# A change to a kernel

A Trainium2 kernel in Tile for eight cores. Each change is traced through the code before it is run; then its result is given, and at the end why.

## The inputs

From the reference program:

~~~python
D_MODEL = 1024
BATCH = 1
SEQ = 512
DEPTH = 1
CHUNK = 64
MIX_WIDTH = D_MODEL
A_HEADS = 8
A_KV_HEADS = 2
A_HEAD_DIM = 64
A_WIDTH = A_HEADS * A_HEAD_DIM
WINDOW = 128
WINDOW_CHUNKS = max(1, round(WINDOW / CHUNK))
B_HEADS = 4
B_KEY_DIM = 128
B_VAL_DIM = 128
B_WIDTH = B_HEADS * B_VAL_DIM
ROPE_BASE = 10000.0
GN_EPS = 1e-5
REL_BUCKETS = 32
REL_MAX_DIST = 128
N_GROUPS = 4
EXPERTS_PER_GROUP = 4
N_EXPERTS = N_GROUPS * EXPERTS_PER_GROUP
TOP_K_IN_GROUP = 2
D_EXPERT = 512
RMS_EPS = 1e-6
IN_SPLITS = [A_WIDTH, A_KV_HEADS * A_HEAD_DIM, A_KV_HEADS * A_HEAD_DIM,
             B_HEADS * B_KEY_DIM, B_HEADS * B_KEY_DIM, B_WIDTH, B_WIDTH]
IN_COLS = sum(IN_SPLITS)
kernel_name = "hymba_swa_sink_retention_hier_moe"
_drawn_inputs = setup_float32
def setup_float32(seed: int = 0) -> dict:
    key = jax.random.key(0)
    ks = jax.random.split(key, 17)
    f = jnp.float32
    nrm = lambda k, shape, s: jax.random.normal(k, shape, f) * s
    return {
        "x": nrm(ks[0], (BATCH, SEQ, D_MODEL), 1.0),
        "norm1_g": 1.0 + nrm(ks[1], (DEPTH, D_MODEL), 0.01),
        "w_in": nrm(ks[2], (DEPTH, D_MODEL, IN_COLS), D_MODEL ** -0.5),
        "attn_sinks": nrm(ks[3], (DEPTH, A_HEADS), 0.5),
        "rel_bias": nrm(ks[4], (REL_BUCKETS, A_HEADS), 0.5),
        "ret_gn_g": 1.0 + nrm(ks[5], (DEPTH, B_WIDTH), 0.01),
        "w_out": nrm(ks[6], (DEPTH, MIX_WIDTH, D_MODEL), MIX_WIDTH ** -0.5),
        "norm2_g": 1.0 + nrm(ks[7], (DEPTH, D_MODEL), 0.01),
        "router_group_w": nrm(ks[8], (DEPTH, D_MODEL, N_GROUPS), D_MODEL ** -0.5),
        "router_group_b": nrm(ks[9], (DEPTH, N_GROUPS), 0.01),
        "router_expert_w": nrm(ks[10], (DEPTH, D_MODEL, N_EXPERTS), D_MODEL ** -0.5),
        "router_expert_b": nrm(ks[11], (DEPTH, N_EXPERTS), 0.01),
        "w_gate": nrm(ks[12], (DEPTH, N_EXPERTS, D_MODEL, D_EXPERT), D_MODEL ** -0.5),
        "w_up": nrm(ks[13], (DEPTH, N_EXPERTS, D_MODEL, D_EXPERT), D_MODEL ** -0.5),
        "w_down": nrm(ks[14], (DEPTH, N_EXPERTS, D_EXPERT, D_MODEL), D_EXPERT ** -0.5),
        "final_norm_g": 1.0 + nrm(ks[15], (D_MODEL,), 0.01),
    }
def setup_float32(seed=0):
    import zlib
    import numpy as np
    out = dict(_drawn_inputs(seed))
    spreads = {}
    factors = {'norm1_g': 3.044,
     'attn_sinks': 64.0,
     'ret_gn_g': 5.344,
     'norm2_g': 4.455,
     'router_group_b': 36.768,
     'router_expert_b': 16.765,
     'final_norm_g': 32.846}
    for name, (base, spread) in spreads.items():
        noise = np.random.default_rng([zlib.crc32(name.encode()), seed]).standard_normal(out[name].shape)
        drawn = base * np.exp(spread * noise) if base else spread * noise
        out[name] = __import__('jax').numpy.asarray(drawn.astype(out[name].dtype))
    for name, factor in factors.items():
        out[name] = (out[name] * factor).astype(out[name].dtype)
    return out
def setup_inputs():
    return {k: jnp.asarray(v).astype(jnp.bfloat16) for k, v in setup_float32(0).items()}
~~~

## The kernel

This version passes the check below. Parts that the changes do not touch are left out, as marked.

~~~python
import math
import numpy as np
from concourse import mybir
import concourse.bass as bass
F32 = mybir.dt.float32
BF = mybir.dt.bfloat16
I32 = mybir.dt.int32
ALU = mybir.AluOpType
ACT = mybir.ActivationFunctionType
AX = mybir.AxisListType
CORES = ("core_a", "core_b", "hbm")
CAP = 96
G8 = [list(range(8))]
def input_shard_spec():
    return {
        "w_gate": (None, CORES, None, None),
        "w_up": (None, CORES, None, None),
        "w_down": (None, CORES, None, None),
    }
def _bucket(rel):
    n = np.abs(rel)
    large = 8 + (
        np.log(np.maximum(n, 1).astype(np.float32) / np.float32(8))
        / np.float32(math.log(16))
        * np.float32(8)
    ).astype(np.int32)
    large = np.minimum(large, 15)
    return np.where(rel > 0, 16, 0) + np.where(n < 8, n, large)
# ... lines 29 to 73 left out
    cb = np.zeros((128, 4 * 128 + 256), np.float32)
# ... lines 75 to 82 left out
def kernel(tc, ins, outs):
    nc = tc.nc
    pid = nc.partition_id()
    T = {k: nc.inline_tensor(v, name="tab_" + k) for k, v in _tables().items()}
    scr = nc.dram_tensor("bias_scratch", [8 * 319], BF, kind="Internal")
# ... lines 88 to 90 left out
    V, S, P, PE = nc.vector, nc.scalar, nc.gpsimd, nc.tensor
    from contextlib import ExitStack
    with ExitStack() as es:
        cp = es.enter_context(tc.sbuf_pool(name="cp", bufs=1))
        wp = es.enter_context(tc.sbuf_pool(name="wp", bufs=2))
        def T1(shape, dt, name, tag=None):
            return cp.tile(shape, dt, name=name, tag=tag or name)
        def after(inst, other, sync=False):
            kind = mybir.DependencyClass.Sync if sync else mybir.DependencyClass.NoSync
            name = other if isinstance(other, str) else other.ins.name
            tc.add_manual_dep(inst.ins, name, mybir.DependencyInfo(kind, mybir.DependencyReason.DATA), reason="order")
        half = pid % 2
        duo = pid // 2
        def pinned(eng):
            last = [None]
            class Pin:
                def __getattr__(self, op):
                    f = getattr(eng, op)
                    def call(*args, **kw):
                        inst = f(*args, **kw)
                        if last[0] is not None:
                            after(inst, last[0])
                        last[0] = inst
                        return inst
                    return call
            return Pin()
        PE, V, S, P = pinned(nc.tensor), pinned(nc.vector), pinned(nc.scalar), pinned(nc.gpsimd)
        ij = T1([128, 256], BF, "ij")
        xt = T1([128, 3, 1024], BF, "xt", "s0")
        g8 = T1([16, 128], BF, "g8")
        oh = T1([32, 319], BF, "oh")
        rb = T1([32, 8], BF, "rb")
        nc.sync.dma_start(out=xt[:, 1, :], in_=x[bass.ds(256 * half, 128), :])
        nc.sync.dma_start(out=xt[0:64, 0, :], in_=x[bass.ds(192 * half, 64), :])
        nc.scalar.dma_start(out=rb[:], in_=ins["rel_bias"][:, :])
        nc.scalar.dma_start(out=oh[:], in_=T["onehot"][:, :])
        nc.scalar.dma_start(out=ij[:], in_=T["ij"][:, :])
        nc.scalar.dma_start(out=g8[0:8], in_=ins["norm1_g"][0].rearrange("(k p) -> k p", p=128))
        nc.scalar.dma_start(out=g8[8:16], in_=ins["norm2_g"][0].rearrange("(k p) -> k p", p=128))
        nc.sync.dma_start(out=xt[:, 2, :], in_=x[bass.ds(256 * half + 128, 128), :])
        win = T1([128, 8, 832], BF, "win", "s3")
        wv = w_in.rearrange("(k p) c -> p k c", p=128)
        def load_win(src, dst, n):
            return nc.sync.dma_start(out=win[:, :, dst : dst + n], in_=wv[:, :, bass.ds(src, n)])
        rot = T1([128, 2, 2, 256], F32, "rot")
        def load_rot(g):
            nc.sync.dma_start(
                out=rot[:, :, g, :], in_=T["rot"][bass.ds(pid, 1), :, :, g : g + 1, :].rearrange("o p t g c -> (o p) t (g c)")
            )
        load_win(1280 + 128 * duo, 0, 128)
# ... lines 141 to 150 left out
        ident = c32[:, 0:128]
# ... lines 152 to 155 left out
        dec = T1([128, 128], F32, "dec")
        nc.gpsimd.dma_start(out=dec[:], in_=T["dec"][bass.ds(duo, 1)].rearrange("o m n -> (o m) n"))
        gnb = T1([128, 128], BF, "gnb")
        nc.gpsimd.dma_start(out=gnb[:], in_=ins["ret_gn_g"][0:1, bass.ds(128 * duo, 128)].partition_broadcast(128))
        amask = T1([128, 2, 192], BF, "amask")
        nc.gpsimd.dma_start(out=amask[:], in_=T["amask"][bass.ds(half, 1)].rearrange("o p t c -> (o p) t c"))
        identb = ij[:, 0:128]
        mhalf = T1([128, 4], F32, "mhalf")
        V.memset(mhalf[:], -0.5)
        def rsqrt(o, i, eps):
            V.tensor_scalar(o, i, eps, None, ALU.add)
            return P.tensor_tensor(o, o, mhalf[0 : o.shape[0], 0 : o.shape[1]], ALU.pow)
        fp_ctx = tc.psum_pool(name="fp", bufs=4)
        fp = fp_ctx.__enter__()
        pj_ctx = tc.psum_pool(name="pjp", bufs=4)
        pjp = pj_ctx.__enter__()
        def PS(shape, name, dt=F32):
            return fp.tile(shape, dt, name=name, tag="a")
        def PJ(name):
            return pjp.tile([128, 512], F32, name=name, tag="pj")
        zt = T1([128, 512], BF, "zt")
        V.memset(zt[:], 0.0)
        ones = T1([128, 128], F32, "ones")
        P.memset(ones[:], 1.0)
        wps = PS([128, 512], "wps")
        def idle(n):
            for _ in range(n):
                PE.matmul(wps[:], lhsT=zt[:, 0:128], rhs=zt[:], start=True, stop=True)
        idle(5)
        g12 = T1([128, 16], F32, "g12")
        gps = PS([128, 16], "gps", BF)
        PE.transpose(gps[:], g8[:], identb[0:16, 0:16])
        V.tensor_scalar(g12[:], gps[:], 32.0, None, ALU.mult)
        idle(1)
        rbd = T1([32, 2], BF, "rbd")
        P.tensor_copy(rbd[:], rb[:, bass.ds(2 * duo, 2)])
        fps = PS([2, 319], "fps")
        PE.matmul(fps[:], lhsT=rbd[:], rhs=oh[:], start=True, stop=True)
        fsb = T1([2, 319], BF, "fsb")
        S.activation(fsb[:], fps[:], ACT.Copy, scale=8.0)
        hk = T1([128, 2, 192], BF, "hk")
        for h in range(2):
            f = fsb[h : h + 1, :]
            nc.gpsimd.dma_start(out=hk[:, h, :], in_=bass.AP(f.tensor, f.offset, [list(f.ap[0]), [1, 128], [1, 192]]))
        ssq = T1([128, 3], F32, "ssq")
        rs1 = T1([128, 3], F32, "rs1")
        g1, g2 = g12[:, 0:8], g12[:, 8:16]
        junk = wp.tile([128, 1024], BF, name="junk")
        V.scalar_tensor_tensor(junk[:], xt[:, 1, :], 1.0, xt[:, 1, :], ALU.mult, ALU.mult, accum_out=ssq[:, 1:2])
        junk = wp.tile([128, 1024], BF, name="junk")
        S.activation(junk[:], xt[:, 2, :], ACT.Square, accum_out=ssq[:, 2:3])
        xh = T1([128, 8, 320], BF, "xh", "s1")
        xl = T1([128, 8, 320], BF, "xl", "s2")
        toks = (slice(0, 64), slice(64, 192), slice(192, 320))
        pk = [PJ("pk0"), PJ("pk1")]
        def part(out, t, k, c0, c1):
            for n, src in enumerate((xh, xl)):
                PE.matmul(out, lhsT=src[:, k, toks[t]], rhs=win[:, k, c0:c1], start=k == 0 and n == 0, stop=k == 7 and n == 1)
        def proj(out, t, c0, c1):
            for k in range(8):
                part(out, t, k, c0, c1)
        def turned(k):
            tp = PS([128, 320], "tp")
            ks_ = slice(128 * k, 128 * k + 128)
            PE.matmul(tp[:, 64:192], lhsT=xt[:, 1, ks_], rhs=identb, start=True, stop=True)
            PE.matmul(tp[:, 0:64], lhsT=xt[0:64, 0, ks_], rhs=identb[0:64, 0:64], start=True, stop=True)
            PE.matmul(tp[:, 192:320], lhsT=xt[:, 2, ks_], rhs=identb, start=True, stop=True)
            S.activation(xh[:, k, :], tp[:], ACT.Copy, scale=g1[:, k : k + 1])
            V.scalar_tensor_tensor(xl[:, k, :], tp[:], g1[:, k : k + 1], xh[:, k, :], ALU.mult, ALU.subtract)
        for k in range(3):
            turned(k)
        rsqrt(rs1[:, 1:3], ssq[:, 1:3], 1024e-6)
        idle(2)
        for k in range(8):
            if k + 3 < 8:
                turned(k + 3)
            for t in range(2):
                part(pk[t][:, 0:128], t + 1, k, 0, 128)
        junk = wp.tile([128, 1024], BF, name="junk")
        S.activation(junk[0:64], xt[0:64, 0, :], ACT.Square, accum_out=ssq[0:64, 0:1])
        dg = T1([128, 320], F32, "dg")
        for t in range(2):
            P.tensor_scalar(dg[:, toks[t + 1]], identb, rs1[:, t + 1 : t + 2], None, ALU.mult)
        snd = T1([128, 2, 2, 128], F32, "snd")
        vt = T1([128, 2, 128], F32, "vt")
        rk = T1([128, 2, 128], F32, "rk")
# ... lines 242 to 247 left out
        def rotate(dst, src, r, tab):
            ta = wp.tile([128, 128], F32, name="ta")
            tb = wp.tile([128, 128], F32, name="tb")
            V.scalar_tensor_tensor(ta[:], src, r, tab[:, 0:128], ALU.mult, ALU.mult)
            V.scalar_tensor_tensor(tb[:, 0:64], src[:, 64:128], r, tab[:, 128:192], ALU.mult, ALU.mult)
            V.scalar_tensor_tensor(tb[:, 64:128], src[:, 0:64], r, tab[:, 192:256], ALU.mult, ALU.mult)
            V.tensor_tensor(dst, ta[:], tb[:], ALU.add)
        for t in range(2):
            r = rs1[:, t + 1 : t + 2]
            rotate(rk[:, t, :], pk[t][:, 0:128], r, rot[:, t, 0, :])
            pv = PJ("pv")
            proj(pv[:, 0:128], t + 1, 128, 256)
            S.activation(vt[:, t, :], pv[:, 0:128], ACT.Copy, scale=r)
        rsqrt(rs1[0:64, 0:1], ssq[0:64, 0:1], 1024e-6)
        P.tensor_scalar(dg[0:64, toks[0]], identb[0:64, 0:64], rs1[0:64, 0:1], None, ALU.mult)
        lst = PS([128, 128], "lst")
        for t in range(2):
            PE.matmul(lst[:], lhsT=rk[:, t, :], rhs=vt[:, t, :], start=t == 0, stop=t == 1)
        lsum = T1([128, 128], F32, "lsum")
        V.tensor_copy(lsum[:], lst[:])
        lst0 = PS([128, 128], "lst0")
        PE.matmul(lst0[:], lhsT=rk[:, 0, :], rhs=vt[:, 0, :], start=True, stop=True)
        l0g = T1([128, 128], F32, "l0g")
        S.activation(l0g[:], lst0[:], ACT.Copy, scale=col[:, 1:2])
        S.copy(win[:, :, 576:640], win[:, :, 512:576])
        rall = T1([128, 8, 128], F32, "rall", "s4")
        ag = tc.collective(replica_groups=G8, shared_outs=[rall[:]], sems=1)
        cc = ag.__enter__()
        inc = cc.remote_dma_broadcast_einops(rall[:], lsum[:], remote_sem=cc.sems[0], repeat="R p f -> S p R f")
        trig_state = cc.last_trigger.ins.name
        cc.wait_inc(cc.sems[0], inc, acquire=[rall[:]])
        ag.__exit__(None, None, None)
        after(load_gb, trig_state, True)
        for t in range(2):
            pq = PJ("pq")
            proj(pq[:, 0:128], t + 1, 256, 384)
            rotate(rq[:, t, :], pq[:, 0:128], rs1[:, t + 1 : t + 2], rot[:, t, 1, :])
        hm = T1([128, 2, 2, 192], BF, "hm")
        for t in range(2):
            P.tensor_tensor(hm[:, t], hk[:], amask[:, t, :].unsqueeze(1).to_broadcast([128, 2, 192]), ALU.add)
        nsink = T1([128, 2], F32, "nsink")
        P.tensor_scalar(nsink[:], sinkb[:], -1.0, None, ALU.mult)
        gn = T1([128, 128], F32, "gn")
        P.tensor_scalar(gn[:], gnb[:], 0.5, None, ALU.mult)
        rh = T1([128, 2], F32, "rh")
        P.tensor_scalar(rh[:], rs1[:, 1:3], 0.5, None, ALU.mult)
# ... lines 294 to 297 left out
        rr_ready = P.tensor_tensor(rr[:, 1, :], l0g[:], rr[:, 0, :], ALU.add)
        def to_T(dst, src):
            tt = PS([128, 128], "tt")
            PE.transpose(tt[:], src, ident)
            S.copy(dst, tt[:])
# ... lines 303 to 321 left out
        sds, zbs, sms, pts, vgs = [], [], [], [], []
        def att_scores(t):
            c = slice(128 * t, 128 * t + 128)
            sa = [PS([128, 192], f"sa{h}") for h in range(2)]
            for h in range(2):
                PE.matmul(sa[h][:], lhsT=ij[:, 128:256], rhs=hm[:, t, h], start=True, stop=False)
            for h in range(2):
                hp_ = slice(64 * h, 64 * h + 64)
                PE.matmul(sa[h][:], lhsT=aqT[hp_, c], rhs=akT[hp_, 128 * t : 128 * t + 192], start=False, stop=True)
            return sa
        def ret_scores(t):
            sp_ = PJ("sps")[:, 0:128]
            PE.matmul(sp_, lhsT=kT[:, t, :], rhs=qT[:, t, :], start=True, stop=True)
            sd = T1([128, 128], F32, f"sd{t}")
            V.tensor_tensor(sd[:], sp_, dec[:], ALU.mult)
            sds.append(sd)
        def softmax(t, sa):
            sm = T1([128, 16], F32, f"sm{t}")
            for h in range(2):
                V.tensor_reduce(sm[:, h : h + 1], sa[h][:], AX.X, ALU.max)
            V.scalar_tensor_tensor(sm[:, 2:4], sm[:, 0:2], -0.125, nsink[:], ALU.mult, ALU.min)
            for h in range(2):
                S.activation(ptl[t][:, h, 64:256], sa[h][:], ACT.Exp, bias=sm[:, 2 + h : 3 + h], scale=0.125, accum_out=sm[:, 4 + h : 5 + h])
            V.tensor_tensor(sm[:, 6:8], sm[:, 2:4], nsink[:], ALU.subtract)
            S.activation(sm[:, 8:10], sm[:, 6:8], ACT.Exp)
            sms.append(sm)
        def probs(t):
            k0 = 64 if t == 0 else 0
            kk = 128 - k0
            sm = sms[t]
            pT = PS([128, 2, 2, 128], "pT")
            for h in range(2):
                PE.transpose(pT[0:kk, 0, h, :], ptl[t][:, h, k0:128], ident)
                PE.transpose(pT[:, 1, h, :], ptl[t][:, h, 128:256], ident)
            pTs = T1([128, 2, 2, 128], F32, f"pTs{t}")
            S.copy(pTs[0:kk, 0], pT[0:kk, 0])
            V.tensor_copy(pTs[:, 1], pT[:, 1])
            V.tensor_tensor(sm[:, 10:12], sm[:, 4:6], sm[:, 8:10], ALU.add)
            V.reciprocal(sm[:, 12:14], sm[:, 10:12])
            pts.append(pTs)
        def val_gate(t):
            vg = PJ("vg")
            proj(vg[:, 0:192], t + 1, 640, 832)
            vgs.append(vg)
            V.tensor_scalar(va[:, t + 1, :], vg[:, 0:64], rs1[:, t + 1 : t + 2], None, ALU.mult)
        sts = []
        def ret_out(t):
            o_ps = PJ("ops")[:, 0:128]
            PE.matmul(o_ps, lhsT=sds[t][:], rhs=vt[:, t, :], start=True, stop=False)
            PE.matmul(o_ps, lhsT=qT[:, t, :], rhs=rr[:, t, :], start=False, stop=True)
            o_sb = T1([128, 128], F32, f"o{t}")
            S.copy(o_sb[:], o_ps)
            st = T1([128, 12], F32, f"st{t}")
            V.bn_stats(st[:, 0:6], o_ps)
            V.bn_aggr(st[:, 6:8], st[:, 0:6])
            rsqrt(st[:, 8:9], st[:, 7:8], 1e-5)
            sts.append((o_sb, st))
        def ret_norm(t):
            o_sb, st = sts[t]
            gr = T1([128, 128], F32, f"gr{t}")
            S.activation(gr[:], gn[:], ACT.Copy, scale=st[:, 8:9])
            zb = T1([128, 128], F32, f"zb{t}")
            V.scalar_tensor_tensor(zb[:], o_sb[:], st[:, 6:7], gr[:], ALU.subtract, ALU.mult)
            zbs.append(zb)
        def ret_gate(t):
            th = wp.tile([128, 128], F32, name="th")
            S.activation(th[:], vgs[t][:, 64:192], ACT.Tanh, scale=rh[:, t : t + 1])
            gt = wp.tile([128, 128], F32, name="gt")
            V.scalar_tensor_tensor(gt[:], vgs[t][:, 64:192], rs1[:, t + 1 : t + 2], zbs[t][:], ALU.mult, ALU.mult)
            V.scalar_tensor_tensor(snd[:, 1, t, :], th[:], 1.0, gt[:], ALU.add, ALU.mult)
        def att_out(t):
            ya = PS([128, 2, 64], "ya")
            kk = 128 if t else 64
            for h in range(2):
                PE.matmul(ya[:, h, :], lhsT=pts[t][0:kk, 0, h, :], rhs=va[0:kk, t, :], start=True, stop=False)
                PE.matmul(ya[:, h, :], lhsT=pts[t][:, 1, h, :], rhs=va[:, t + 1, :], start=False, stop=True)
            for h in range(2):
                S.activation(snd[:, 0, t, 64 * h : 64 * h + 64], ya[:, h, :], ACT.Copy, scale=sms[t][:, 12 + h : 13 + h])
        ret_scores(0)
        ret_scores(1)
        sa = att_scores(0)
        softmax(0, sa)
        sa = att_scores(1)
        vh = PJ("vh")
        proj(vh[0:64, 0:64], 0, 640, 704)
        softmax(1, sa)
        V.tensor_scalar(va[0:64, 0, :], vh[0:64, 0:64], rs1[0:64, 0:1], None, ALU.mult)
        val_gate(0)
        ret_out(0)
        ret_out(1)
        probs(0)
        ret_norm(0)
        ret_norm(1)
        ret_gate(0)
        val_gate(1)
        probs(1)
        ret_gate(1)
        att_out(0)
        att_out(1)
        pj_ctx.__exit__(None, None, None)
        fp_ctx.__exit__(None, None, None)
        ps = es.enter_context(tc.psum_pool(name="ps", bufs=4, reuse_waits="tile"))
        pb = es.enter_context(tc.psum_pool(name="pb", bufs=2, reuse_waits="tile"))
        rcv = T1([128, 2, 2, 128], F32, "rcv")
        pieces = [(lambda y: y[:, 1]), (lambda y: y[:, 0, 0]), (lambda y: y[:, 0, 1])]
        with tc.collective(replica_groups=G8, shared_outs=[rcv[:]], sems=3) as cc:
            incs = []
            for sem, pc in zip(cc.sems, pieces):
                f = "t f" if pc is pieces[0] else "f"
                incs.append(cc.remote_dma_broadcast_einops(
                    pc(rcv), pc(snd), remote_sem=sem, rearrange=f"R (S b) {f} -> S (R b) {f}", sizes={"b": 16}
                ))
            trig_mix = cc.last_trigger.ins.name
            for sem, pc, inc in zip(cc.sems, pieces, incs):
                cc.wait_inc(sem, inc, acquire=[pc(rcv)])
        xo = T1([64, 1024], BF, "xo")
        for t in range(2):
            for hf in range(2):
                p0 = 32 * t + 16 * hf
                nc.sync.dma_start(out=xo[p0 : p0 + 16, :], in_=x[bass.ds(256 * hf + 128 * t + 16 * pid, 16), :])
        rwb = T1([128, 8, 20], BF, "rwb")
        nc.sync.dma_start(out=rwb[:, :, 0:4], in_=ins["router_group_w"][0].rearrange("(k p) e -> p k e", p=128))
        nc.sync.dma_start(out=rwb[:, :, 4:20], in_=ins["router_expert_w"][0].rearrange("(k p) e -> p k e", p=128))
        rbb = T1([64, 20], BF, "rbb")
        nc.sync.dma_start(out=rbb[:, 0:4], in_=ins["router_group_b"][0:1, :].partition_broadcast(64))
        nc.sync.dma_start(out=rbb[:, 4:20], in_=ins["router_expert_b"][0:1, :].partition_broadcast(64))
        cb = T1([128, 768], BF, "cb")
        nc.sync.dma_start(out=cb[:], in_=T["cb"][:, :])
        gfb = T1([64, 1024], BF, "gfb")
        nc.sync.dma_start(out=gfb[:], in_=ins["final_norm_g"].rearrange("(o d) -> o d", o=1).partition_broadcast(64))
        late = []
        def later(out, in_):
            late.append(nc.sync.dma_start(out=out, in_=in_))
        wo = T1([128, 8, 1024], BF, "wo")
        wov = ins["w_out"][0].rearrange("(k p) d -> p k d", p=128)
        for k in range(0, 8, 2):
            later(wo[:, k : k + 2], wov[:, k : k + 2])
        wg = T1([128, 2, 8, 512], BF, "wg")
        wu = T1([128, 2, 8, 512], BF, "wu")
        wd = T1([128, 2, 4, 1024], BF, "wd")
        for e in range(2):
            for w, src, n in ((wg, "w_gate", 4), (wu, "w_up", 4), (wd, "w_down", 2)):
                v = ins[src][0, e].rearrange("(k p) f -> p k f", p=128)
                for q in range(2):
                    later(w[:, e, n * q : n * q + n], v[:, n * q : n * q + n])
        rw = T1([128, 8, 20], F32, "rw")
        P.tensor_tensor(rw[:], rwb[:], g2.unsqueeze(2).to_broadcast([128, 8, 20]), ALU.mult)
        rbias = T1([64, 20], F32, "rbias")
        P.tensor_copy(rbias[:], rbb[:])
        mm = T1([128, 8, 2, 64], BF, "mm")
        mT = pb.tile([128, 2, 2, 4, 64], F32, name="mT", tag="pj")
        def mixed(b):
            src = mT[:, b, :, 0:2, :].rearrange("p t j (i c) -> p t (j i) c", i=2)
            for t in range(2):
                PE.transpose(mT[:, b, t, 0:2, :].rearrange("p j c -> p (j c)"), rcv[:, b, t, :], ident)
            hi = mm[:, 4 * b : 4 * b + 4, 0].rearrange("p k (t c) -> p t k c", t=2)
            lo = mm[:, 4 * b : 4 * b + 4, 1].rearrange("p k (t c) -> p t k c", t=2)
            for t in range(2):
                S.copy(hi[:, t], src[:, t])
                V.tensor_tensor(lo[:, t], src[:, t], hi[:, t], ALU.subtract)
        x1T = T1([128, 8, 64], F32, "x1T")
        x1g = T1([128, 8, 64], BF, "x1g", "rk")
        sq = T1([128, 8, 64], BF, "sq", "rq")
        xlo = T1([128, 8, 64], F32, "xlo", "pTs1")
        lgss = pb.tile([64, 2, 512], F32, name="lgss", tag="pj")
        lg_ps, ss_ps = lgss[:, 0, 0:20], lgss[:, 1, 0:1]
        pay = T1([64, 1024], BF, "pay", "pTs0")
        x1p = [ps.tile([128, 2, 2, 64], F32, name=f"x1p{g}", tag="a") for g in range(4)]
        def opened(g):
            PE.matmul(x1p[g][:].rearrange("p a b c -> p (a b c)"), lhsT=zt[:, 0:128], rhs=zt[:, 0:256], start=True, stop=False)
        def col_of(g, dd):
            return slice(128 * (2 * g + dd), 128 * (2 * g + dd) + 128)
        for _ in range(6):
            PE.matmul(x1p[0][:].rearrange("p a b c -> p (a b c)"), lhsT=zt[:, 0:128], rhs=zt[:, 0:256], start=True, stop=True)
        for g in range(4):
            opened(g)
            for dd in range(2):
                PE.matmul(x1p[g][:, dd, 0], lhsT=xo[:, col_of(g, dd)], rhs=identb[0:64, 0:64], start=False, stop=False)
        mixed(1)
        for g in range(4):
            for dd in range(2):
                for kk in range(4, 8):
                    PE.matmul(x1p[g][:, dd], lhsT=wo[:, kk, col_of(g, dd)], rhs=mm[:, kk], start=False, stop=False)
        mixed(0)
        for g in range(4):
            for dd in range(2):
                for kk in range(4):
                    PE.matmul(x1p[g][:, dd], lhsT=wo[:, kk, col_of(g, dd)], rhs=mm[:, kk], start=False, stop=dd == 1 and kk == 3)
            ds_ = slice(2 * g, 2 * g + 2)
            S.copy(xlo[:, ds_], x1p[g][:, :, 1])
            V.tensor_tensor(x1T[:, ds_], x1p[g][:, :, 0], xlo[:, ds_], ALU.add)
            V.tensor_tensor(x1g[:, ds_], x1T[:, ds_], g2[:, ds_].unsqueeze(2).to_broadcast([128, 2, 64]), ALU.mult)
            last_sq = S.activation(sq[:, ds_], x1T[:, ds_], ACT.Square)
        ptps = [ps.tile([64, 512], BF, name=f"ptp{hf}", tag="a") for hf in range(2)]
        for g in range(4):
            for d in range(2 * g, 2 * g + 2):
                c = 128 * (d % 4)
                PE.transpose(ptps[g // 2][:, c : c + 128], x1g[:, d, :], identb)
            for d in range(2 * g, 2 * g + 2):
                last_ss = PE.matmul(ss_ps, lhsT=sq[:, d, :], rhs=cb[:, 256:257], start=d == 0, stop=d == 7)
            for d in range(2 * g, 2 * g + 2):
                PE.matmul(lg_ps, lhsT=x1T[:, d, :], rhs=rw[:, d, :], start=d == 0, stop=d == 7)
        PE, V, S, P = nc.tensor, nc.vector, nc.scalar, nc.gpsimd
        def warm(n, behind, lhsT=None):
            w = ps.tile([128, 512], F32, name="warm", tag="a")
            lhsT = identb if lhsT is None else lhsT
            for _ in range(n):
                i = PE.matmul(w[0 : lhsT.shape[1], :], lhsT=lhsT, rhs=cb[0 : lhsT.shape[0], 0:512], start=True, stop=True)
                if behind is not None:
                    after(i, behind)
        rt = T1([64, 16], F32, "rt")
        rsqrt(rt[:, 1:2], ss_ps, 1024e-6)
        for hf in range(2):
            after(S.copy(pay[:, 512 * hf : 512 * hf + 512], ptps[hf][:]), last_sq)
        al = T1([128, 2, 4, 512], BF, "al", "s2")
        al2 = T1([128, 4, 20], F32, "al2")
        pay2 = T1([64, 20], F32, "pay2")
        P.memset(pay2[:], 0.0)
        ag = tc.collective(replica_groups=G8, shared_outs=[al[:], al2[:]], sems=3)
        cc = ag.__enter__()
        for hf in range(2):
            inc0 = cc.remote_dma_broadcast_einops(
                al[:, hf], pay[:, 512 * hf : 512 * hf + 512], remote_sem=cc.sems[hf], repeat="R (a b) c -> S (R b) a c", sizes={"b": 16}
            )
        trig_x1 = cc.last_trigger.ins.name
        lg = T1([64, 20], F32, "lg")
        V.scalar_tensor_tensor(lg[:], lg_ps, rt[:, 1:2], rbias[:], ALU.mult, ALU.add)
# ... lines 549 to 572 left out
        )
        for hf in range(2):
            cc.wait_inc(cc.sems[hf], inc0, acquire=[al[:, hf]])
        cc.wait_inc(cc.sems[2], inc1, acquire=[al2[:]])
        ag.__exit__(None, None, None)
        for i, d in enumerate(late):
            dep = rr_ready if i < 5 else trig_mix if i < 12 else trig_x1
            after(d, dep, True)
        S.activation(rt[:, 9:10], ex[:, 0:1], ACT.Silu)
        x1t = pb.tile([64, 1024], F32, name="x1t", tag="pj")
        for d in range(8):
            i = PE.transpose(x1t[:, 128 * d : 128 * d + 128], x1T[:, d, :], ident)
            after(i, last_ss)
        x1b = T1([64, 1024], BF, "x1b", "pt0")
        S.copy(x1b[:], x1t[:])
        gf = T1([64, 1024], F32, "gf", "rot")
        after(S.activation(gf[:], gfb[:], ACT.Copy, scale=32.0), last_sq)
        warm(8, i, pay[:, 896:1024])
        mk = T1([128, 4, 2], BF, "mk")
        V.tensor_scalar(mk[:], al2[:, :, bass.ds(2 * pid, 2)], 0.0, None, ALU.is_gt)
        cw = T1([128, 4, 2], F32, "cw")
        P.tensor_copy(cw[:], al2[:, :, bass.ds(2 * pid, 2)])
        pos_ps = ps.tile([128, 4, 2], F32, name="posps", tag="a")
        PE.matmul(pos_ps[:], lhsT=cb[:, 128:256], rhs=mk[:], start=True, stop=False)
# ... lines 597 to 604 left out
        Y = T1([128, 2, 4, 512], BF, "Y", "s0")
        mk16 = T1([128, 4, 16], BF, "mk16")
        P.tensor_scalar(mk16[:], al2[:, :, 0:16], 0.0, None, ALU.is_gt)
        cnt_ps = ps.tile([128, 16], F32, name="cntps", tag="a")
# ... lines 609 to 612 left out
        def hidden(base, C, pool):
            sel = pool.tile([128, 4, 2, C], BF, name="sel")
            selw = pool.tile([128, 4, 2, C], BF, name="selw")
            hg = pool.tile([128, 2, 8, C], BF, name="hg")
            sc = pool.tile([C, 2, 4, 128], BF, name="sc")
            if base:
                pmb = pool.tile([128, 4, 2], F32, name="pmb")
# ... lines 620 to 630 left out
            for e in range(2):
                for q in range(2):
                    hp = ps.tile([128, 4, C], F32, name="hp", tag="a")
# ... lines 634 to 643 left out
                gu = pb.tile([128, 2, 4, 128], F32, name="gu", tag="pj")
# ... lines 645 to 651 left out
                sg = pool.tile([128, 4, C], BF, name=f"sg{e}")
                S.activation(sg[:], gu[:, 0, :, 0:C], ACT.Silu)
                ac = pool.tile([128, 4, C], BF, name=f"ac{e}")
                V.tensor_tensor(ac[:], gu[:, 1, :, 0:C], sg[:], ALU.mult)
                acs.append(ac)
            scp = ps.tile([C, 2, 4, 128], BF, name="scp", tag="a")
# ... lines 658 to 662 left out
        def scatter(acs, sc, C, pool, dst, add):
            ys = pool.tile([C, 2, 2, 512], BF, name="ys")
            yps = [pb.tile([C, 2, 512], F32, name="yp", tag="pj") for e in range(2)]
            def down(e, h):
                for f in range(4):
                    PE.matmul(
                        yps[e][:, h, :], lhsT=acs[e][:, f, :], rhs=wd[:, e, f, 512 * h : 512 * h + 512], start=f == 0, stop=f == 3
                    )
                if e:
                    V.tensor_copy(ys[:, e, h], yps[e][:, h, :])
                else:
                    S.copy(ys[:, e, h], yps[e][:, h, :])
            down(0, 0)
            down(0, 1)
            for h in range(2):
                down(1, h)
                for s in range(4):
                    yo = ps.tile([128, 512], F32, name="yo", tag="a")
# ... lines 681 to 686 left out
                    else:
                        V.tensor_copy(dst[:, h, s], yo[:])
        def give_back(src, dst):
            with tc.collective(replica_groups=G8, shared_outs=[dst[:]], sems=2) as cc:
                for h in range(2):
                    inc = cc.remote_dma_broadcast_einops(
                        dst[:, h], src[:, h], remote_sem=cc.sems[h], rearrange="R (S b) a c -> S (R b) a c", sizes={"b": 16}
                    )
                for h in range(2):
                    cc.wait_inc(cc.sems[h], inc, acquire=[dst[:, h]])
        oa = T1([128, 2, 4, 512], BF, "oa", "s3")
        rf = T1([128, 4], F32, "rf")
        def final(parts):
# ... lines 700 to 703 left out
            zp = pb.tile([64, 2, 512], F32, name="zp", tag="pj")
# ... lines 705 to 745 left out
        with tc.If(nmax > CAP):
            Yov = T1([128, 2, 4, 512], BF, "Yov", "wo")
            with tc.sbuf_pool(name="mo", bufs=1) as mo:
                def block(b):
                    C = min(128, 512 - b)
                    scatter(*hidden(b, C, mo), C, mo, Yov, b > CAP)
                    if b + C < 512:
                        with tc.If(nmax > b + C):
                            block(b + C)
# ... lines 755 to 759 left out
~~~

## The check

Each version is built for the chip and then run in the instruction-level simulator with its race detector on. The run must end, and the outputs must be finite and agree with the reference within bounds. A version can fail by a data race, a semaphore race, a deadlock, NaN or inf, wrong values, a read of memory that it has not written, or a refusal by the build. The simulator fills memory that was never written with NaN and refuses most reads of bytes that still belong to an earlier tile. Tile gives a tile its slot at its first write; tiles of one tag take their slots in the order in which the code first writes them, while other ready work may be reordered; a deadlock over slots is found when the kernel is built.

## Change 1, to the kernel above

~~~diff
--- before.py
+++ after.py
@@ -117,16 +117,16 @@
         PE, V, S, P = pinned(nc.tensor), pinned(nc.vector), pinned(nc.scalar), pinned(nc.gpsimd)
         ij = T1([128, 256], BF, "ij")
         xt = T1([128, 3, 1024], BF, "xt", "s0")
-        g8 = T1([16, 128], BF, "g8")
+        g8 = [T1([8, 128], BF, f"g8{i}") for i in range(2)]
         oh = T1([32, 319], BF, "oh")
         rb = T1([32, 8], BF, "rb")
         nc.sync.dma_start(out=xt[:, 1, :], in_=x[bass.ds(256 * half, 128), :])
         nc.sync.dma_start(out=xt[0:64, 0, :], in_=x[bass.ds(192 * half, 64), :])
+        nc.scalar.dma_start(out=ij[:], in_=T["ij"][:, :])
+        for i, name in enumerate(("norm1_g", "norm2_g")):
+            nc.scalar.dma_start(out=g8[i][:], in_=ins[name][0].rearrange("(k p) -> k p", p=128))
+        nc.scalar.dma_start(out=oh[:], in_=T["onehot"][:, :])
         nc.scalar.dma_start(out=rb[:], in_=ins["rel_bias"][:, :])
-        nc.scalar.dma_start(out=oh[:], in_=T["onehot"][:, :])
-        nc.scalar.dma_start(out=ij[:], in_=T["ij"][:, :])
-        nc.scalar.dma_start(out=g8[0:8], in_=ins["norm1_g"][0].rearrange("(k p) -> k p", p=128))
-        nc.scalar.dma_start(out=g8[8:16], in_=ins["norm2_g"][0].rearrange("(k p) -> k p", p=128))
         nc.sync.dma_start(out=xt[:, 2, :], in_=x[bass.ds(256 * half + 128, 128), :])
         win = T1([128, 8, 832], BF, "win", "s3")
         wv = w_in.rearrange("(k p) c -> p k c", p=128)
@@ -165,6 +165,9 @@
         def rsqrt(o, i, eps):
             V.tensor_scalar(o, i, eps, None, ALU.add)
             return P.tensor_tensor(o, o, mhalf[0 : o.shape[0], 0 : o.shape[1]], ALU.pow)
+        def prsqrt(o, i, eps):
+            P.tensor_scalar(o, i, eps, None, ALU.add)
+            return P.tensor_tensor(o, o, mhalf[0 : o.shape[0], 0 : o.shape[1]], ALU.pow)
         fp_ctx = tc.psum_pool(name="fp", bufs=4)
         fp = fp_ctx.__enter__()
         pj_ctx = tc.psum_pool(name="pjp", bufs=4)
@@ -181,12 +184,13 @@
         def idle(n):
             for _ in range(n):
                 PE.matmul(wps[:], lhsT=zt[:, 0:128], rhs=zt[:], start=True, stop=True)
-        idle(5)
+        idle(4)
         g12 = T1([128, 16], F32, "g12")
-        gps = PS([128, 16], "gps", BF)
-        PE.transpose(gps[:], g8[:], identb[0:16, 0:16])
-        V.tensor_scalar(g12[:], gps[:], 32.0, None, ALU.mult)
-        idle(1)
+        gps = PS([128, 2, 8], "gps", BF)
+        for i in range(2):
+            PE.transpose(gps[:, i], g8[i][:], identb[0:8, 0:8])
+        V.tensor_scalar(g12[:], gps[:].rearrange("p i k -> p (i k)"), 32.0, None, ALU.mult)
+        idle(4)
         rbd = T1([32, 2], BF, "rbd")
         P.tensor_copy(rbd[:], rb[:, bass.ds(2 * duo, 2)])
         fps = PS([2, 319], "fps")
@@ -203,7 +207,7 @@
         junk = wp.tile([128, 1024], BF, name="junk")
         V.scalar_tensor_tensor(junk[:], xt[:, 1, :], 1.0, xt[:, 1, :], ALU.mult, ALU.mult, accum_out=ssq[:, 1:2])
         junk = wp.tile([128, 1024], BF, name="junk")
-        S.activation(junk[:], xt[:, 2, :], ACT.Square, accum_out=ssq[:, 2:3])
+        V.scalar_tensor_tensor(junk[:], xt[:, 2, :], 1.0, xt[:, 2, :], ALU.mult, ALU.mult, accum_out=ssq[:, 2:3])
         xh = T1([128, 8, 320], BF, "xh", "s1")
         xl = T1([128, 8, 320], BF, "xl", "s2")
         toks = (slice(0, 64), slice(64, 192), slice(192, 320))
@@ -224,8 +228,8 @@
             V.scalar_tensor_tensor(xl[:, k, :], tp[:], g1[:, k : k + 1], xh[:, k, :], ALU.mult, ALU.subtract)
         for k in range(3):
             turned(k)
-        rsqrt(rs1[:, 1:3], ssq[:, 1:3], 1024e-6)
-        idle(2)
+        prsqrt(rs1[:, 1:3], ssq[:, 1:3], 1024e-6)
+        idle(1)
         for k in range(8):
             if k + 3 < 8:
                 turned(k + 3)
@@ -258,7 +262,7 @@
             pv = PJ("pv")
             proj(pv[:, 0:128], t + 1, 128, 256)
             S.activation(vt[:, t, :], pv[:, 0:128], ACT.Copy, scale=r)
-        rsqrt(rs1[0:64, 0:1], ssq[0:64, 0:1], 1024e-6)
+        prsqrt(rs1[0:64, 0:1], ssq[0:64, 0:1], 1024e-6)
         P.tensor_scalar(dg[0:64, toks[0]], identb[0:64, 0:64], rs1[0:64, 0:1], None, ALU.mult)
         lst = PS([128, 128], "lst")
         for t in range(2):
@@ -369,26 +373,20 @@
             o_ps = PJ("ops")[:, 0:128]
             PE.matmul(o_ps, lhsT=sds[t][:], rhs=vt[:, t, :], start=True, stop=False)
             PE.matmul(o_ps, lhsT=qT[:, t, :], rhs=rr[:, t, :], start=False, stop=True)
-            o_sb = T1([128, 128], F32, f"o{t}")
-            S.copy(o_sb[:], o_ps)
             st = T1([128, 12], F32, f"st{t}")
             V.bn_stats(st[:, 0:6], o_ps)
             V.bn_aggr(st[:, 6:8], st[:, 0:6])
-            rsqrt(st[:, 8:9], st[:, 7:8], 1e-5)
-            sts.append((o_sb, st))
-        def ret_norm(t):
-            o_sb, st = sts[t]
-            gr = T1([128, 128], F32, f"gr{t}")
-            S.activation(gr[:], gn[:], ACT.Copy, scale=st[:, 8:9])
-            zb = T1([128, 128], F32, f"zb{t}")
-            V.scalar_tensor_tensor(zb[:], o_sb[:], st[:, 6:7], gr[:], ALU.subtract, ALU.mult)
-            zbs.append(zb)
+            prsqrt(st[:, 8:9], st[:, 7:8], 1e-5)
+            sts.append((o_ps, st))
         def ret_gate(t):
+            o_ps, st = sts[t]
             th = wp.tile([128, 128], F32, name="th")
             S.activation(th[:], vgs[t][:, 64:192], ACT.Tanh, scale=rh[:, t : t + 1])
             gt = wp.tile([128, 128], F32, name="gt")
-            V.scalar_tensor_tensor(gt[:], vgs[t][:, 64:192], rs1[:, t + 1 : t + 2], zbs[t][:], ALU.mult, ALU.mult)
-            V.scalar_tensor_tensor(snd[:, 1, t, :], th[:], 1.0, gt[:], ALU.add, ALU.mult)
+            V.scalar_tensor_tensor(gt[:], vgs[t][:, 64:192], rs1[:, t + 1 : t + 2], gn[:], ALU.mult, ALU.mult)
+            V.scalar_tensor_tensor(th[:], th[:], 1.0, gt[:], ALU.add, ALU.mult)
+            V.scalar_tensor_tensor(gt[:], o_ps, st[:, 6:7], th[:], ALU.subtract, ALU.mult)
+            S.activation(snd[:, 1, t, :], gt[:], ACT.Copy, scale=st[:, 8:9])
         def att_out(t):
             ya = PS([128, 2, 64], "ya")
             kk = 128 if t else 64
@@ -399,29 +397,35 @@
                 S.activation(snd[:, 0, t, 64 * h : 64 * h + 64], ya[:, h, :], ACT.Copy, scale=sms[t][:, 12 + h : 13 + h])
         ret_scores(0)
         ret_scores(1)
-        sa = att_scores(0)
-        softmax(0, sa)
-        sa = att_scores(1)
+        sa = [att_scores(t) for t in range(2)]
+        softmax(0, sa[0])
+        ret_out(0)
+        ret_out(1)
+        softmax(1, sa[1])
         vh = PJ("vh")
         proj(vh[0:64, 0:64], 0, 640, 704)
-        softmax(1, sa)
         V.tensor_scalar(va[0:64, 0, :], vh[0:64, 0:64], rs1[0:64, 0:1], None, ALU.mult)
         val_gate(0)
-        ret_out(0)
-        ret_out(1)
         probs(0)
-        ret_norm(0)
-        ret_norm(1)
-        ret_gate(0)
         val_gate(1)
         probs(1)
+        ret_gate(0)
         ret_gate(1)
         att_out(0)
+        xo = T1([64, 1024], BF, "xo")
+        x1p = []
+        def opened(g):
+            x1p.append(PJ("x1p"))
+            p = x1p[g][:, 0:128].rearrange("p (d c) -> p d c", d=2)
+            PE.matmul(x1p[g][:, 0:128], lhsT=zt[:, 0:128], rhs=zt[:, 0:128], start=True, stop=False)
+            for dd in range(2):
+                PE.matmul(p[:, dd], lhsT=xo[:, col_of(g, dd)], rhs=identb[0:64, 0:64], start=False, stop=False)
+        def col_of(g, dd):
+            return slice(128 * (2 * g + dd), 128 * (2 * g + dd) + 128)
+        for g in range(3):
+            opened(g)
         att_out(1)
-        pj_ctx.__exit__(None, None, None)
-        fp_ctx.__exit__(None, None, None)
-        ps = es.enter_context(tc.psum_pool(name="ps", bufs=4, reuse_waits="tile"))
-        pb = es.enter_context(tc.psum_pool(name="pb", bufs=2, reuse_waits="tile"))
+        opened(3)
         rcv = T1([128, 2, 2, 128], F32, "rcv")
         pieces = [(lambda y: y[:, 1]), (lambda y: y[:, 0, 0]), (lambda y: y[:, 0, 1])]
         with tc.collective(replica_groups=G8, shared_outs=[rcv[:]], sems=3) as cc:
@@ -434,21 +438,22 @@
             trig_mix = cc.last_trigger.ins.name
             for sem, pc, inc in zip(cc.sems, pieces, incs):
                 cc.wait_inc(sem, inc, acquire=[pc(rcv)])
-        xo = T1([64, 1024], BF, "xo")
+        def gated(**kw):
+            after(nc.sync.dma_start(**kw), trig_state, True)
         for t in range(2):
             for hf in range(2):
                 p0 = 32 * t + 16 * hf
-                nc.sync.dma_start(out=xo[p0 : p0 + 16, :], in_=x[bass.ds(256 * hf + 128 * t + 16 * pid, 16), :])
+                gated(out=xo[p0 : p0 + 16, :], in_=x[bass.ds(256 * hf + 128 * t + 16 * pid, 16), :])
         rwb = T1([128, 8, 20], BF, "rwb")
-        nc.sync.dma_start(out=rwb[:, :, 0:4], in_=ins["router_group_w"][0].rearrange("(k p) e -> p k e", p=128))
-        nc.sync.dma_start(out=rwb[:, :, 4:20], in_=ins["router_expert_w"][0].rearrange("(k p) e -> p k e", p=128))
+        gated(out=rwb[:, :, 0:4], in_=ins["router_group_w"][0].rearrange("(k p) e -> p k e", p=128))
+        gated(out=rwb[:, :, 4:20], in_=ins["router_expert_w"][0].rearrange("(k p) e -> p k e", p=128))
         rbb = T1([64, 20], BF, "rbb")
-        nc.sync.dma_start(out=rbb[:, 0:4], in_=ins["router_group_b"][0:1, :].partition_broadcast(64))
-        nc.sync.dma_start(out=rbb[:, 4:20], in_=ins["router_expert_b"][0:1, :].partition_broadcast(64))
+        gated(out=rbb[:, 0:4], in_=ins["router_group_b"][0:1, :].partition_broadcast(64))
+        gated(out=rbb[:, 4:20], in_=ins["router_expert_b"][0:1, :].partition_broadcast(64))
         cb = T1([128, 768], BF, "cb")
-        nc.sync.dma_start(out=cb[:], in_=T["cb"][:, :])
+        gated(out=cb[:], in_=T["cb"][:, :])
         gfb = T1([64, 1024], BF, "gfb")
-        nc.sync.dma_start(out=gfb[:], in_=ins["final_norm_g"].rearrange("(o d) -> o d", o=1).partition_broadcast(64))
+        gated(out=gfb[:], in_=ins["final_norm_g"].rearrange("(o d) -> o d", o=1).partition_broadcast(64))
         late = []
         def later(out, in_):
             late.append(nc.sync.dma_start(out=out, in_=in_))
@@ -469,11 +474,12 @@
         rbias = T1([64, 20], F32, "rbias")
         P.tensor_copy(rbias[:], rbb[:])
         mm = T1([128, 8, 2, 64], BF, "mm")
-        mT = pb.tile([128, 2, 2, 4, 64], F32, name="mT", tag="pj")
-        def mixed(b):
-            src = mT[:, b, :, 0:2, :].rearrange("p t j (i c) -> p t (j i) c", i=2)
+        mT = [PS([128, 2, 128], "mT") for _ in range(2)]
+        def turn_mixed(b):
             for t in range(2):
-                PE.transpose(mT[:, b, t, 0:2, :].rearrange("p j c -> p (j c)"), rcv[:, b, t, :], ident)
+                PE.transpose(mT[b][:, t, :], rcv[:, b, t, :], ident)
+        def split_mixed(b):
+            src = mT[b][:].rearrange("p t (j c) -> p t j c", c=32)
             hi = mm[:, 4 * b : 4 * b + 4, 0].rearrange("p k (t c) -> p t k c", t=2)
             lo = mm[:, 4 * b : 4 * b + 4, 1].rearrange("p k (t c) -> p t k c", t=2)
             for t in range(2):
@@ -482,37 +488,31 @@
         x1T = T1([128, 8, 64], F32, "x1T")
         x1g = T1([128, 8, 64], BF, "x1g", "rk")
         sq = T1([128, 8, 64], BF, "sq", "rq")
-        xlo = T1([128, 8, 64], F32, "xlo", "pTs1")
-        lgss = pb.tile([64, 2, 512], F32, name="lgss", tag="pj")
-        lg_ps, ss_ps = lgss[:, 0, 0:20], lgss[:, 1, 0:1]
         pay = T1([64, 1024], BF, "pay", "pTs0")
-        x1p = [ps.tile([128, 2, 2, 64], F32, name=f"x1p{g}", tag="a") for g in range(4)]
-        def opened(g):
-            PE.matmul(x1p[g][:].rearrange("p a b c -> p (a b c)"), lhsT=zt[:, 0:128], rhs=zt[:, 0:256], start=True, stop=False)
-        def col_of(g, dd):
-            return slice(128 * (2 * g + dd), 128 * (2 * g + dd) + 128)
-        for _ in range(6):
-            PE.matmul(x1p[0][:].rearrange("p a b c -> p (a b c)"), lhsT=zt[:, 0:128], rhs=zt[:, 0:256], start=True, stop=True)
+        def mixed_by(g, b):
+            p = x1p[g][:, 0:128].rearrange("p (d c) -> p d c", d=2)
+            for dd in range(2):
+                for kk in range(4 * b, 4 * b + 4):
+                    for n in range(2):
+                        PE.matmul(
+                            p[:, dd], lhsT=wo[:, kk, col_of(g, dd)], rhs=mm[:, kk, n], start=False,
+                            stop=b == 0 and dd == 1 and kk == 3 and n == 1,
+                        )
+        turn_mixed(1)
+        split_mixed(1)
+        turn_mixed(0)
         for g in range(4):
-            opened(g)
-            for dd in range(2):
-                PE.matmul(x1p[g][:, dd, 0], lhsT=xo[:, col_of(g, dd)], rhs=identb[0:64, 0:64], start=False, stop=False)
-        mixed(1)
+            mixed_by(g, 1)
+        split_mixed(0)
         for g in range(4):
-            for dd in range(2):
-                for kk in range(4, 8):
-                    PE.matmul(x1p[g][:, dd], lhsT=wo[:, kk, col_of(g, dd)], rhs=mm[:, kk], start=False, stop=False)
-        mixed(0)
-        for g in range(4):
-            for dd in range(2):
-                for kk in range(4):
-                    PE.matmul(x1p[g][:, dd], lhsT=wo[:, kk, col_of(g, dd)], rhs=mm[:, kk], start=False, stop=dd == 1 and kk == 3)
+            mixed_by(g, 0)
             ds_ = slice(2 * g, 2 * g + 2)
-            S.copy(xlo[:, ds_], x1p[g][:, :, 1])
-            V.tensor_tensor(x1T[:, ds_], x1p[g][:, :, 0], xlo[:, ds_], ALU.add)
-            V.tensor_tensor(x1g[:, ds_], x1T[:, ds_], g2[:, ds_].unsqueeze(2).to_broadcast([128, 2, 64]), ALU.mult)
-            last_sq = S.activation(sq[:, ds_], x1T[:, ds_], ACT.Square)
-        ptps = [ps.tile([64, 512], BF, name=f"ptp{hf}", tag="a") for hf in range(2)]
+            p = x1p[g][:, 0:128].rearrange("p (d c) -> p d c", d=2)
+            V.tensor_tensor(x1g[:, ds_], p, g2[:, ds_].unsqueeze(2).to_broadcast([128, 2, 64]), ALU.mult)
+            last_sq = S.activation(sq[:, ds_], p, ACT.Square)
+            V.tensor_copy(x1T[:, ds_], p)
+        lg_ps, ss_ps = PS([64, 20], "lgps")[:], PS([64, 1], "ssps")[:]
+        ptps = [PS([64, 512], f"ptp{hf}", BF) for hf in range(2)]
         for g in range(4):
             for d in range(2 * g, 2 * g + 2):
                 c = 128 * (d % 4)
@@ -520,7 +520,11 @@
             for d in range(2 * g, 2 * g + 2):
                 last_ss = PE.matmul(ss_ps, lhsT=sq[:, d, :], rhs=cb[:, 256:257], start=d == 0, stop=d == 7)
             for d in range(2 * g, 2 * g + 2):
-                PE.matmul(lg_ps, lhsT=x1T[:, d, :], rhs=rw[:, d, :], start=d == 0, stop=d == 7)
+                last_lg = PE.matmul(lg_ps, lhsT=x1T[:, d, :], rhs=rw[:, d, :], start=d == 0, stop=d == 7)
+        pj_ctx.__exit__(None, None, None)
+        fp_ctx.__exit__(None, None, None)
+        ps = es.enter_context(tc.psum_pool(name="ps", bufs=4, reuse_waits="tile"))
+        pb = es.enter_context(tc.psum_pool(name="pb", bufs=2, reuse_waits="tile"))
         PE, V, S, P = nc.tensor, nc.vector, nc.scalar, nc.gpsimd
         def warm(n, behind, lhsT=None):
             w = ps.tile([128, 512], F32, name="warm", tag="a")
@@ -532,7 +536,9 @@
         rt = T1([64, 16], F32, "rt")
         rsqrt(rt[:, 1:2], ss_ps, 1024e-6)
         for hf in range(2):
-            after(S.copy(pay[:, 512 * hf : 512 * hf + 512], ptps[hf][:]), last_sq)
+            i = (S.copy if hf else V.tensor_copy)(pay[:, 512 * hf : 512 * hf + 512], ptps[hf][:])
+            if hf:
+                after(i, last_sq)
         al = T1([128, 2, 4, 512], BF, "al", "s2")
         al2 = T1([128, 4, 20], F32, "al2")
         pay2 = T1([64, 20], F32, "pay2")
@@ -576,13 +582,13 @@
         cc.wait_inc(cc.sems[2], inc1, acquire=[al2[:]])
         ag.__exit__(None, None, None)
         for i, d in enumerate(late):
-            dep = rr_ready if i < 5 else trig_mix if i < 12 else trig_x1
+            dep = rr_ready if i < 7 else trig_mix if i < 12 else trig_x1
             after(d, dep, True)
         S.activation(rt[:, 9:10], ex[:, 0:1], ACT.Silu)
         x1t = pb.tile([64, 1024], F32, name="x1t", tag="pj")
         for d in range(8):
             i = PE.transpose(x1t[:, 128 * d : 128 * d + 128], x1T[:, d, :], ident)
-            after(i, last_ss)
+            after(i, last_lg)
         x1b = T1([64, 1024], BF, "x1b", "pt0")
         S.copy(x1b[:], x1t[:])
         gf = T1([64, 1024], F32, "gf", "rot")
~~~

### Trace

1. Hunks in order.
- `g8` becomes two `[8,128]` tiles with reordered scalar-queue DMAs.
- `prsqrt` is added, with both steps on `P`.
- `idle` counts become 4, 4, 1; `gps` becomes `[128,2,8]` BF with two transposes.
- The square sum of `xt[:,2]` moves from `S` to `V`.
- `rs1` and `st` use `prsqrt`.
- `ret_out` keeps `o_ps` in PSUM; `ret_norm` goes, and `ret_gate` is rewritten.
- Order: both `att_scores`, then `ret_out` between the softmaxes.
- `xo`, `x1p` (tag "pj", four banks), `opened` and `col_of` move before the mix collective.
- `gated` wraps seven loads.
- `mT` becomes two "a" tiles; `mixed` is split; `xlo` goes; `lg_ps`, `ss_ps` and `ptps` move to pool `fp`.
- Pool exits move after the logits.
- `pay` copies, the `late` threshold and an `after` target change.

2. `g8`: both tiles are fully written, `g8[0]` by `norm1_g`, `g8[1]` by `norm2_g`. The transposes write `gps[:,0]` at bytes 0 to 15 and `gps[:,1]` at bytes 16 to 31. The Trainium skill's PSUM page says a 2-byte transpose writes two slots at a time as one word. Each run here is 8 elements from a 4-byte boundary, so every pair is an aligned word. The flattened view gives 16 columns, matching `g12`. Closed.

3. `prsqrt`: is any operand in PSUM, which GpSimd cannot reach? `ssq`, `rs1`, `st` and `mhalf` are all T1 tiles in SBUF. The one PSUM input, `ss_ps`, still goes through `rsqrt`, whose first step is `V.tensor_scalar`. Legal.

4. `V.scalar_tensor_tensor(junk[:], xt[:, 2, :], ...)` has two SBUF inputs starting at partition 0 and `accum_out=ssq[:, 2:3]`. Same sum as before, and same form as the neighbour for column 1. Nothing wrong.

5. `ret_gate` algebra. Before: (o − mean)·gn·rstd, times gate·r, times (tanh+1). Now `gt` = vg·r·gn, `th` = (th+1)·gt, `gt` = (o_ps − mean)·th, then `S.activation` scales by `st[:, 8:9]`. The same product. PSUM inputs per V instruction: the first has `vgs`, the third `o_ps`, each with an SBUF partner, so at most one. `sts` now holds `(o_ps, st)`, matching the unpacking. `zbs` has no remaining reader in the printed code. Values agree.

6. "pj" slots (4). By hand: sps0 = A, sps1 = B, ops0 = C, ops1 = D. `ret_scores` frees A and B through the `V.tensor_tensor` against `dec`. `vh` takes one of these, `vg0` the other. `vg1` comes while C and D are held by `o_ps` until `ret_gate`. Does it wait on `ret_gate(0)`, whose V operations are pinned behind `val_gate(1)`'s V operation? `vh` is freed by `V.tensor_scalar(va[0:64, 0, :], vh[0:64, 0:64], ...)`, which stands before `val_gate(1)`. Slots come from a free pool, so `vg1` takes `vh`'s. No cycle. After `ret_gate(0)` and `ret_gate(1)` all four are free for x1p0 to x1p3.

7. "a" slots (4). `att_scores` for t = 0 and 1 hold four tiles. `softmax(0)` frees two, `softmax(1)` two more, and neither needs a new "a" tile. `wps` is last used by the printed `idle(1)`; lines 303 to 321 are left out. Later `mT[1]`, `mT[0]`, `lgps`, `ssps` and `ptp0`, `ptp1`: six tiles, of which two are freed by `split_mixed` before the `ptps`. Fits.

8. Accumulation in `x1p[g]`: one start=True matmul over columns 0 to 127 writes zeros and sets the bits; all others use start=False. Each group has its own bank. `mixed_by` adds hi and lo for 8 kk values, stop at dd=1, kk=3, n=1. Arithmetic fine.

9. Who writes `xo` before `opened` reads it? After `att_out(0)` comes `xo = T1([64, 1024], BF, "xo")`, which only names a tile. `for g in range(3): opened(g)` runs at once. At g=0, dd=0 it issues `PE.matmul(p[:, dd], lhsT=xo[:, col_of(g, dd)], ...)`, reading `xo[0:64, 0:128]`; g=2, dd=1 reads columns 640 to 767; after `att_out(1)`, `opened(3)` reads 768 to 1023.

10. The only writers of `xo` are `gated(out=xo[p0 : p0 + 16, :], in_=...)` for p0 = 0, 16, 32, 48. They are traced after `opened(3)`, after the collective block. The old version had the DMAs before `opened`; there dependency tracking made the read wait on them. Now the eight reads are traced with no prior write. Could tracking order them the other way? Tile derives RAW from access history, so an earlier-traced read has no producer; the later DMA can only get a WAR edge, to wait for the read. `gated` adds only `after(..., trig_state, True)` on the DMA itself, no edge onto the matmul.

11. Does another statement fill `xo` first? Its tag is its own name, "xo", with one buffer in `cp`, and the gap between `T1` and `opened` is fully shown. No. So the operand has no slot from a first write, and its bytes are never-written memory when PE loads them. This follows on every schedule.

12. Remaining: the pool exits precede `rsqrt(rt[:, 1:2], ss_ps, ...)`, the `ptps` copies and the `lg_ps` read. These are reads of `fp` tiles after `fp_ctx.__exit__`; whether the exit itself cuts their lifetime is builder behaviour not printed. A second doubt, met later. `x1T` is written from `p` by `V.tensor_copy` before the logits read it; `late` thresholds only change which trigger releases a load; `trig_state` is defined earlier.

13. Weighing: `xo` is certain and first. A cycle is unlikely, since the read would wait on nothing. NaN in `x1p` would be the consequence if the read were let through, but the read itself is met first. A builder refusal of the unwritten operand is the nearest alternative. Forecast: the version should fail as PE reads `xo` before any DMA has written it.

Verdict before the run: it reads memory that it has not written, or goes out of bounds (chance of passing: 3 in 100).

### Result

The version read memory that it had not written, or went out of bounds.

~~~text
concourse.bass_interp.WorkerFailure: Worker process crashed during simulation: 1 (exit code 1), 2 (exit code 1), 3 (exit code 1), 4 (exit code 1), 5 (exit code 1), 6 (exit code 1), 7 (exit code 1), 8 (exit code 1)
Worker 1 raised RuntimeError: Attempt to read data for sbuf tensor xo_614 (id: 75) accessed memory that's uninitialized
(The other workers' errors are in this exception's `raised`, and on stderr.)
~~~

## Trying a fix

Steps 9 to 11 found this fault: the message's `xo_614` is the tile `xo`, read by `opened(0)` with no DMA traced before it, on workers 1 to 8 alike. The repair traces the four loads, with `gated`, right after the tile, so every `opened` waits for them.

~~~diff
--- before.py
+++ after.py
@@ -414,4 +414,10 @@
         att_out(0)
         xo = T1([64, 1024], BF, "xo")
+        def gated(**kw):
+            after(nc.sync.dma_start(**kw), trig_state, True)
+        for t in range(2):
+            for hf in range(2):
+                p0 = 32 * t + 16 * hf
+                gated(out=xo[p0 : p0 + 16, :], in_=x[bass.ds(256 * hf + 128 * t + 16 * pid, 16), :])
         x1p = []
         def opened(g):
@@ -439,10 +445,4 @@
             for sem, pc, inc in zip(cc.sems, pieces, incs):
                 cc.wait_inc(sem, inc, acquire=[pc(rcv)])
-        def gated(**kw):
-            after(nc.sync.dma_start(**kw), trig_state, True)
-        for t in range(2):
-            for hf in range(2):
-                p0 = 32 * t + 16 * hf
-                gated(out=xo[p0 : p0 + 16, :], in_=x[bass.ds(256 * hf + 128 * t + 16 * pid, 16), :])
         rwb = T1([128, 8, 20], BF, "rwb")
         gated(out=rwb[:, :, 0:4], in_=ins["router_group_w"][0].rearrange("(k p) e -> p k e", p=128))
~~~

Four loads of 16 rows fill all 64 rows before the eight `xo` matmuls in program order, so each has a producer. `PE` now waits on loads gated by `trig_state`, an earlier trigger of the same core, so no cycle appears. The loads need no new space. The main risk is a hidden fault in the reads of `ss_ps`, `ptps` and `lg_ps` after the pool exits, although the build accepted them. A pass is likelier than not. Chance of passing: 77 in 100.

The patched version passed the check.

The run confirms that tracing the four loads before `opened` is enough; the patched version was not run on a chip. This is a cure: it adds only the missing write-before-read order and keeps the whole change. It also shows that the late `fp` reads pass. "on workers 1 to 8 alike" goes too far: the message names `xo_614` for worker 1 and gives the others only exit code 1. With the tile and `gated` moved along with them, the loads could also stand right after `after(load_gb, trig_state, True)`.

## Why change 1 failed

The deciding rule is Tile's dependency tracking, which goes by the order in which the code traces accesses: a later load can only be ordered behind an earlier read. In the kernel before the change the four loads were traced before `opened`, which protected the same matmuls.

A chip would be harmed too: with no wait on the loads, PE would take whatever bytes lie in `xo` into `x1p`, the residual term. Not run on a chip.

The trace in hindsight. The forecast was right, by the real cause; steps 9 to 11 decided it, and they hold.

Step 1's "`gated` wraps seven loads" counts statements: the one for `xo` runs four times, so ten loads are gated.

Step 7 is true in what it states, but it leaves out the two `pT` and two `ya` tiles, also tag "a". The count still fits four slots: the copies into `pTs` free the `pT` tiles, and `att_out`'s `S.activation` reads free the `ya` tiles.

Step 6 holds: when `vg1` comes, `vg0` and the two `o_ps` tiles hold three slots, so `vh`'s is the only one that can come free, and the patched version, which leaves these lines unchanged, was built and passed. Step 12's doubt, reads of `fp` tiles after `fp_ctx.__exit__`, is in the patched version unchanged, and that version passed, so it is settled for the check.

To carry over. When a change reorders the reads and writes of a tile in a Tile kernel, check that each write whose bytes a read needs is still traced before that read; moving the tile's declaration along with the reader writes nothing.
